# A change to a kernel

A Trainium2 kernel in raw Bass. Each change is traced through the code before it is run; then its result is given, and at the end why.

## The inputs

From the reference program:

~~~python
D_MODEL = 1024
BATCH = 1
SEQ = 512
DEPTH = 2
DEC_BATCH = 8
DEC_SEQ = 4
PAST_LEN = 256
PAGE_SIZE = 128
HEAD_DIM = 64
ROPE_THETA = 10000.0
A_HEADS = 8
A_KV_HEADS = 2
IDX_HEADS = 4
IDX_DIM = 64
A_TOPK_MAX = 256
A_WIDTH = A_HEADS * HEAD_DIM
B_WIDTH = D_MODEL // 2
CONV_W = 3
C_HEADS = 16
C_KV_HEADS = 4
C_WIDTH = C_HEADS * HEAD_DIM
CMP_BLOCK = 32
CMP_STRIDE = 16
SLC_BLOCK = 64
SLC_TOPN = 16
WINDOW = 512
D_FF = ((8 * D_MODEL + 3 * 256 - 1) // (3 * 256)) * 256
LN_EPS = 1e-5
ALPHA = (2 * DEPTH) ** 0.25
BETA = (8 * DEPTH) ** -0.25
Q_BLOCK = 128
N_AB = (DEPTH + 1) // 2
N_C = DEPTH // 2
AB_SIZES = (A_WIDTH, A_KV_HEADS * HEAD_DIM, A_KV_HEADS * HEAD_DIM, IDX_HEADS * IDX_DIM, IDX_DIM, IDX_HEADS,
            B_WIDTH, B_WIDTH, B_WIDTH)
AB_IN = sum(AB_SIZES)
AB_SPLITS = tuple(int(s) for s in np.cumsum(AB_SIZES)[:-1])
C_SIZES = (C_WIDTH,) + (C_KV_HEADS * HEAD_DIM,) * 6 + (3 * C_HEADS,)
C_IN = sum(C_SIZES)
F32 = jnp.float32
~~~

The reference program's inputs, by name, type and shape:

~~~text
x_prompt: float32 [1, 512, 1024]
x_sample: float32 [8, 4, 1024]
cache_a_k: float32 [1, 20, 128, 2, 64]
cache_a_v: float32 [1, 20, 128, 2, 64]
cache_a_ik: float32 [1, 20, 128, 64]
state_b_conv: float32 [1, 8, 2, 512]
cache_c_cmp_k: float32 [1, 20, 128, 4, 64]
cache_c_cmp_v: float32 [1, 20, 128, 4, 64]
cache_c_slc_k: float32 [1, 20, 128, 4, 64]
cache_c_slc_v: float32 [1, 20, 128, 4, 64]
state_c_win_k: float32 [1, 8, 256, 4, 64]
state_c_win_v: float32 [1, 8, 256, 4, 64]
page_table: int32 [8, 2]
ab_w_in: float32 [1, 1024, 2628]
ab_conv_w: float32 [1, 3, 512]
ab_w_out: float32 [1, 1024, 1024]
c_w_in: float32 [1, 1024, 2608]
c_cmp_pe_k: float32 [1, 32, 64]
c_cmp_w1_k: float32 [1, 32, 64, 64]
c_cmp_w2_k: float32 [1, 64, 64]
c_cmp_pe_v: float32 [1, 32, 64]
c_cmp_w1_v: float32 [1, 32, 64, 64]
c_cmp_w2_v: float32 [1, 64, 64]
c_w_out: float32 [1, 1024, 1024]
ffn_w_gate: float32 [2, 1024, 2816]
ffn_w_up: float32 [2, 1024, 2816]
ffn_w_down: float32 [2, 2816, 1024]
ln1_g: float32 [2, 1024]
ln1_b: float32 [2, 1024]
ln2_g: float32 [2, 1024]
ln2_b: float32 [2, 1024]
~~~

## The kernel

This version passes the check below. Parts that the changes do not touch are left out, as marked.

~~~python
from contextlib import ExitStack
import numpy as np
import concourse.bass as bass
from concourse import mybir
ALU = mybir.AluOpType
ACT = mybir.ActivationFunctionType
AX_X = mybir.AxisListType.X
F32 = mybir.dt.float32
F32R = mybir.dt.float32r
BF16 = mybir.dt.bfloat16
I32 = mybir.dt.int32
P = 128
D = 1024
KT = D // P
SEQ = 512
NB = SEQ // P
# ... lines 17 to 24 left out
HD = 64
FF = 2816
FT = FF // P
KCH = FT // 2
# ... lines 29 to 78 left out
CONST, AT = constants()
# ... lines 80 to 92 left out
    c.xT = sb("xT", [P, KT, T])
    c.x_sum, c.sq_sum, c.shift = (sb(n, [P, T]) for n in ("x_sum", "sq_sum", "shift"))
    c.eps = sb("eps", [P, 1])
    c.x_hi = sb("x_hi", [P, KT, T], F32R)
    c.x_lo = sb("x_lo", [P, KT, T], F32R)
# ... lines 98 to 101 left out
    c.ps = ctx.enter_context(nc.psum_tensor("ps", [P, 8, 512], F32))
# ... lines 103 to 107 left out
    def sem(signal):
        c.sems.append(c.nc.alloc_semaphore(name=f"{tag}_{signal}"))
        return c.sems[-1]
# ... lines 111 to 120 left out
class Ahead:
    def __init__(self, c, sem, units, scale=1.0):
        self.c, self.units, self.scale = c, units, scale
        self.raw_in = [sem("ahead_raw0"), sem("ahead_raw1")]
        self.hi_made = sem("ahead_hi")
# ... lines 126 to 130 left out
    def wait_raw(self, eng, slot):
        eng.wait_ge(self.raw_in[slot], 16 * len(self.units[slot][0]))
    def split_hi(self, act, slot):
        self.wait_raw(act, slot)
        split_hi(self.c, act, slot, self.units[slot][1], self.scale).then_inc(self.hi_made, 1)
# ... lines 136 to 142 stand in the diff
            cols = slice(h * HALF, (h + 1) * HALF)
            out = c.ps[:, 2 * slot + h, 0:HALF]
            pe.matmul(out, c.w_hi[:, slot, k, :], c.x_hi[:, k, cols], start=k == 0, stop=False)
            pe.matmul(out, c.w_hi[:, slot, k, :], c.x_lo[:, k, cols], start=False, stop=False)
            last = pe.matmul(out, c.w_lo[:, slot, k, :], c.x_hi[:, k, cols], start=False, stop=k == KT - 1)
        return last
    for k in range(KT):
        start.wait_tile(pe, k)
        first = products(0, k)
        if k < SHARED:
# ... lines 153 to 156 left out
def pe_unit(c, pe, slot, kt, k0, x_hi, x_lo, bank, start, stop):
    halves_of = [(c.ps[:, bank + h, 0:HALF], slice(h * HALF, (h + 1) * HALF)) for h in range(2)]
    for k in range(kt):
        first, end = start and k == 0, stop and k == kt - 1
# ... lines 161 to 167 left out
def split_hi(c, act, slot, kt, scale=1.0):
    return act.activation(c.w_hi[:, slot, 0:kt, :], c.w_raw[:, slot, 0:kt, :], ACT.Copy, scale=scale)
def split_lo(c, dve, slot, kt, scale=1.0):
    if scale != 1.0:
        return dve.scalar_tensor_tensor(c.w_lo[:, slot, 0:kt, :], c.w_raw[:, slot, 0:kt, :], scale,
                                        c.w_hi[:, slot, 0:kt, :].bitcast(F32), ALU.mult, ALU.subtract)
    return dve.tensor_tensor(c.w_lo[:, slot, 0:kt, :], c.w_raw[:, slot, 0:kt, :],
                             c.w_hi[:, slot, 0:kt, :].bitcast(F32), ALU.subtract)
# ... lines 176 to 183 left out
class Load:
    early = 0
# ... lines 186 to 189 left out
        self.ident_in, self.const_in, self.ln_in, self.turned, self.evac, self.hi, self.ln_t, self.ln_e = (sem(s) for s in
            ("ident_in", "const_in", "ln_in", "turned", "evac", "x_hi_set", "ln_turned", "ln_evac"))
        self.lo = [sem("x_lo_set_dve"), sem("x_lo_set_pool")]
# ... lines 193 to 221 left out
    def dve(self, dve, split):
        c = self.c
        for k in range(KT):
            dve.wait_ge(self.turned, k + 1)
            b0 = 2 + 2 * (k % 3)
            dve.tensor_copy(c.xT[:, k, 0:SEQ], c.ps[:, b0, :])
            dve.tensor_copy(c.xT[:, k, SEQ:T], c.ps[:, b0 + 1, 0:TS]).then_inc(self.evac, 1)
            if k % 2 == 1:
                self.low(dve, k - 1)
            if k in (4, 6):
                split((k - 4) // 2)
        dve.wait_ge(self.const_in, 16)
# ... lines 234 to 242 left out
    def act(self, act, split):
        for k in range(KT):
            act.wait_ge(self.evac, k + 1)
            act.activation(self.c.x_hi[:, k, :], self.c.xT[:, k, :], ACT.Copy).then_inc(self.hi, 1)
            if k in (3, 5):
                split((k - 3) // 2)
# ... lines 249 to 263 left out
def keep_running(c, pe, bank, n):
    for i in range(n):
        pe.matmul(c.ps[:, bank + i % 2, 0:HALF], c.k("mean"), c.const[:, 0:HALF], start=True, stop=True)
class Moments:
# ... lines 268 to 314 left out
    def sum_sq(self, eng, n):
# ... lines 316 to 319 left out
        eng.tensor_tensor(c.sq_sum[:, :], c.sq_sum[:, :], self.sq[:, n % 2, :], ALU.add).then_inc(self.sq_summed, 1)
# ... lines 321 to 332 left out
    def pe_moments(self, pe):
        keep_running(self.c, pe, MEAN, 3)
# ... lines 335 to 338 left out
class Norm:
    early = 2
    def __init__(self, c, sem, tmp, which):
        self.c, self.which = c, which
        sb = lambda n: tmp.enter_context(c.nc.sbuf_tensor(f"norm{which}_{n}", [TOK, CHUNKS], F32))
# ... lines 344 to 350 stand in the diff
    sync_late = sync
    def pe_late(self, eng, bank):
        pass
    dve_late = pe_late
    def pe(self, pe):
# ... lines 356 to 360 left out
        for i in range(CHUNKS):
            h, o = i // 4, i % 4 * TOK
# ... lines 363 to 369 stand in the diff
        dve.wait_ge(self.m2_set, 1)
        dve.tensor_tensor(self.var[:, :], e2, self.m2[:, :], ALU.subtract).then_inc(self.var_set, 1)
        def centre(k):
            dve.tensor_tensor(halves(c.xT[:, k, :]), halves(c.xT[:, k, :]), c.ps[:, MEAN:MEAN + 2, 0:HALF], ALU.subtract).then_inc(self.centred, 1)
        def scale(k):
            dve.wait_ge(self.spread, 1)
            dve.wait_ge(self.centred, k + 1)
            dve.scalar_tensor_tensor(halves(c.xT[:, k, :]), halves(c.xT[:, k, :]), c.ln_gb[:, self.which, 0, k:k + 1],
                                     c.ps[:, ROOT:ROOT + 2, 0:HALF], ALU.mult, ALU.mult).then_inc(self.scaled, 1)
# ... lines 379 to 420 stand in the diff
    def __init__(self, c, projT, iw, sel, score, best, table, kikT, v_old):
        self.c, self.projT, self.iw, self.sel, self.score, self.best = c, projT, iw, sel, score, best
        self.table, self.kikT, self.v_old = table, kikT, v_old
        self.jobs = [(qb, h) for qb in range(1, NB) for h in range(4)]
        first = [sum((q + 1) * P for q in range(1, qb)) for qb in range(1, NB + 1)]
        self.scores = [score[:, first[i]:first[i + 1]] for i in range(NB - 1)]
        self.relu = [c.sq_sum[:, 0:SEQ], c.shift[:, 0:SEQ]]
    def begin(self, sem, swapped, summed, unit_used):
        self.swapped, self.rope_summed, self.unit_used = swapped, summed, unit_used
# ... lines 430 to 433 left out
    def pe(self, pe, n):
# ... lines 435 to 440 left out
        for j in self.jobs_at(n):
            qb, h = self.jobs[j]
# ... lines 443 to 447 left out
            rows, keys = rows_of(h % 2), (qb + 1) * P
            pe.matmul(c.ps[:, 6 + j % 2, 0:keys], self.projT[rows, 4 + h // 2, qb * P:(qb + 1) * P],
                      self.projT[rows, 7, 0:keys], start=True, stop=True).then_inc(self.scored, 1)
    def act(self, act, n):
        for j in self.jobs_at(n):
            keys = (self.jobs[j][0] + 1) * P
            act.wait_ge(self.scored, j + 1)
            if j >= 2:
                act.wait_ge(self.mixed, j - 1)
            act.activation(self.relu[j % 2][:, 0:keys], self.c.ps[:, 6 + j % 2, 0:keys], ACT.Relu, scale=SCALE).then_inc(self.relud, 1)
    def dve(self, dve, n):
        c, iw = self.c, self.iw
        if n == 0:
            self.linked = Linked(dve, self.link)
            self.taking = take_best(dve, self.linked, self.scores, [self.best[:, i, :] for i in range(NB - 1)], TOPK_P)
        if n == self.SCORES - 1:
            dve.wait_ge(self.iw_turned, 1)
            dve.tensor_scalar(iw[:, 0:NB, :], c.ps[:, 6, :].rearrange("p (b n) -> p b n", b=NB)[:, :, 0:4], 0.5, None, ALU.mult)
            dve.tensor_scalar(iw[0:TS, NB, :], c.ps[0:TS, 7, 0:4], 0.5, None, ALU.mult).then_inc(self.iw_set, 1)
            dve.wait_ge(self.iw_set, 1)
        for j in self.jobs_at(n):
            qb, h = self.jobs[j]
            x, relu = self.scores[qb - 1], self.relu[j % 2][:, 0:(qb + 1) * P]
            dve.wait_ge(self.relud, j + 1)
            if h == 0:
                dve.tensor_scalar(x, relu, iw[:, qb, 0:1], None, ALU.mult).then_inc(self.mixed, 1)
            else:
                dve.wait_ge(self.mixed, j)
                dve.scalar_tensor_tensor(x, relu, iw[:, qb, h:h + 1], x, ALU.mult, ALU.add).then_inc(self.mixed, 1)
        if n == self.TAKE:
            dve.wait_ge(self.mixed, len(self.jobs))
            for qb in range(1, NB):
                own = self.scores[qb - 1][:, qb * P:(qb + 1) * P]
                self.linked(dve.scalar_tensor_tensor(own, c.k("causal"), BIG, own, ALU.mult, ALU.add))
        if n >= self.TAKE:
            for _ in range(self.STEPS):
                next(self.taking, None)
# ... lines 485 to 504 left out
def stage_in_proj(c, name, begin, w, n_q, rope_slabs, plain_slabs, projT, index=None):
    nc = c.nc
    block, sem = stage(c, name)
# ... lines 508 to 515 left out
    raw_loaded = [sem("raw0"), sem("raw1")]
    hi_made, lo_made, unit_used = sem("hi_made"), sem("lo_made"), sem("unit_used")
    swapped, cosed, sined, summed = sem("swapped"), sem("cosed"), sem("sined"), sem("summed")
    with ExitStack() as tmp:
# ... lines 520 to 524 left out
        loads = []
# ... lines 526 to 528 left out
        with block as blk:
            @blk.sync
            def _(sp):
                start.sync(sp)
                for n, slab in enumerate(slabs):
# ... lines 534 to 537 left out
                    if n >= 2:
                        sp.wait_ge(hi_made, n - 1)
                        sp.wait_ge(lo_made, n - 1)
                    load_unit(c, sp, n % 2, slab_pieces(w, slab), raw_loaded[n % 2])
# ... lines 542 to 545 left out
                    index.pool(pool)
            def psum_of(n):
                return c.ps[:, 2 * (n % n_banks):2 * (n % n_banks) + 2, 0:HALF]
# ... lines 549 to 560 stand in the diff
                        hi(n + 1)
                    if index:
                        index.act(act, n)
                    act.wait_ge(unit_used, n + 1)
                    if is_rope[n]:
# ... lines 566 to 568 left out
                        for qd in range(4):
                            o = 32 * (qd ^ 1)
                            last = act.activation(halves(swap[32 * qd:32 * qd + 32, r % 2, :]),
                                                  psum_of(n)[o:o + 32], ACT.Copy)
                        last.then_inc(swapped, 1)
                    else:
                        act.activation(halves(projT[:, place[n], :]), psum_of(n), ACT.Copy).then_inc(swapped, 1)
            @blk.vector
            def _(dve):
                def lo(n):
# ... lines 579 to 585 stand in the diff
                    if 2 <= n + 1 < len(slabs):
                        lo(n + 1)
                    if index:
                        index.dve(dve, n)
                    if is_rope[n]:
# ... lines 591 to 596 left out
                        dve.tensor_tensor(out, out, swap[:, r % 2, :], ALU.add).then_inc(summed, 1)
# ... lines 598 to 600 left out
            def _(pe):
                start.pe(pe)
                pe.wait_ge(lo_made, 2)
                for last in pe_first_pair(c, pe, start):
                    last.then_inc(unit_used, 1)
                start.pe_late(pe, 6)
                for n in range(2, len(slabs)):
                    pe.wait_ge(lo_made, n + 1)
# ... lines 609 to 613 left out
                    pe_unit(c, pe, n % 2, KT, 0, c.x_hi, c.x_lo, 2 * (n % n_banks), True, True).then_inc(unit_used, 1)
def stage_out_proj(c, name, w, row_of, following):
    block, sem = stage(c, name)
    raw_loaded = [sem("raw0"), sem("raw1")]
    hi_made, lo_made, unit_used, added = sem("hi_made"), sem("lo_made"), sem("unit_used"), sem("added")
    ahead = Ahead(c, sem, following)
    PS = lambda n: 2 * (n % 3)
    with ExitStack() as tmp:
        moments = Moments(c, sem, tmp, name, added)
        with block as blk:
            @blk.sync
            def _(sp):
                for n in range(2, KT + 2):
                    sp.wait_ge(hi_made, n - 1)
                    sp.wait_ge(lo_made, n - 1)
                    if n < KT:
# ... lines 630 to 635 stand in the diff
                act.sem_inc(hi_made, 2)
                for n in range(KT):
                    if 2 <= n + 1 < KT:
                        act.wait_ge(raw_loaded[(n + 1) % 2], 16 * n_piece * ((n + 1) // 2))
                        act.wait_ge(unit_used, n)
                        split_hi(c, act, (n + 1) % 2, KT).then_inc(hi_made, 1)
                    if n == KT - 1:
                        act.wait_ge(unit_used, KT - 1)
                        ahead.split_hi(act, 0)
                    if n == 1:
                        moments.act_level(act)
# ... lines 647 to 654 stand in the diff
                def lo(n):
                    dve.wait_ge(hi_made, n + 1)
                    split_lo(c, dve, n % 2, KT).then_inc(lo_made, 1)
                dve.sem_inc(lo_made, 2)
                for n in range(KT):
                    if 2 <= n + 1 < KT:
                        lo(n + 1)
                    if n == KT - 1:
                        ahead.split_lo(dve, 0)
                    dve.wait_ge(unit_used, n + 1)
                    if n >= 2:
                        dve.wait_ge(moments.moved, n + 1)
                    dve.scalar_tensor_tensor(halves(c.xT[:, n, :]), halves(c.xT[:, n, :]), ALPHA,
# ... lines 668 to 674 stand in the diff
            @blk.tensor
            def _(pe):
                for n in range(KT):
                    pe.wait_ge(lo_made, n + 1)
                    if n >= 3:
                        pe.wait_ge(added, n - 2)
                    pe_unit(c, pe, n % 2, KT, 0, c.x_hi, c.x_lo, PS(n), True, True).then_inc(unit_used, 1)
# ... lines 682 to 684 left out
def stage_ffn_up(c, layer, begin, h_hi, h_lo):
    nc = c.nc
    wg, wu = c.dram["ffn_w_gate"][layer], c.dram["ffn_w_up"][layer]
    block, sem = stage(c, "up")
    g_raw, u_raw = sem("gate_raw_in"), sem("up_raw_in")
    g_hi, u_hi, g_lo, u_lo = sem("gate_hi"), sem("up_hi"), sem("gate_lo"), sem("up_lo")
    g_used, u_used = sem("gate_used"), sem("up_used")
    ahead = Ahead(c, sem, [(down_pieces(c.dram["ffn_w_down"][layer], s, slice(0, P)), KCH) for s in range(2)])
    silu, prod, h_top, h_rest = sem("silu"), sem("prod"), sem("h_top"), sem("h_rest")
    with ExitStack() as tmp:
# ... lines 695 to 697 left out
        with block as blk:
            @blk.sync
            def _(sp):
                start.sync(sp)
                with sp.Fori(1, FT) as f:
# ... lines 703 to 705 left out
                    sp.wait_ge(u_lo, f)
                    load_unit(c, sp, 1, up_pieces(wu, cols), u_raw)
                sp.wait_ge(g_lo, FT)
                sp.wait_ge(u_lo, FT)
                ahead.load(sp)
            @blk.scalar
            def _(act):
                def gate_hi(f):
# ... lines 714 to 722 stand in the diff
                    if not first:
                        act.wait_ge(prod, f)
                    act.activation(halves(act_g[:, :]), c.ps[:, 0:2, 0:HALF], ACT.Silu).then_inc(silu, 1)
                def top(f):
                    act.wait_ge(prod, f + 1)
# ... lines 728 to 735 stand in the diff
                top(0)
                with act.Fori(1, FT - 1) as f:
                    gate_hi(f + 1)
                    gate_act(f)
                    up_hi(f + 1)
                    top(f)
                gate_act(FT - 1)
                ahead.split_hi(act, 0)
                top(FT - 1)
                ahead.split_hi(act, 1)
            @blk.vector
            def _(dve):
                def gate_lo(f):
                    dve.wait_ge(g_hi, f + 1)
                    split_lo(c, dve, 0, KT).then_inc(g_lo, 1)
                def up_lo(f):
                    dve.wait_ge(u_hi, f + 1)
                    split_lo(c, dve, 1, KT).then_inc(u_lo, 1)
                def mul(f, first=False):
                    if not first:
                        dve.wait_ge(h_rest, f)
                    dve.wait_ge(silu, f + 1)
                    dve.wait_ge(u_used, f + 1)
                    dve.tensor_tensor(halves(h_f[:, :]), halves(act_g[:, :]), c.ps[:, 2:4, 0:HALF], ALU.mult).then_inc(prod, 1)
                def low(f):
                    dve.wait_ge(h_top, f + 1)
                    at = bass.ds(f, 1)
# ... lines 763 to 770 stand in the diff
                    up_lo(f + 1)
                    low(f)
                tile(0, True)
                with dve.Fori(1, FT - 1) as f:
                    tile(f)
                ahead.split_lo(dve, 0)
                mul(FT - 1)
                low(FT - 1)
                ahead.split_lo(dve, 1)
# ... lines 780 to 783 left out
            def _(pe):
                def tile(f):
                    pe.wait_ge(g_lo, f + 1)
                    pe.wait_ge(silu, f)
                    pe_unit(c, pe, 0, KT, 0, c.x_hi, c.x_lo, 0, True, True).then_inc(g_used, 1)
                    pe.wait_ge(u_lo, f + 1)
                    pe.wait_ge(prod, f)
                    pe_unit(c, pe, 1, KT, 0, c.x_hi, c.x_lo, 2, True, True).then_inc(u_used, 1)
                start.pe(pe)
                pe.wait_ge(g_lo, 1)
                pe.wait_ge(u_lo, 1)
                for last, used in zip(pe_first_pair(c, pe, start), (g_used, u_used)):
                    last.then_inc(used, 1)
                with pe.Fori(1, FT) as f:
                    tile(f)
def stage_ffn_down(c, layer, h_hi, h_lo, following, scale):
    wd = c.dram["ffn_w_down"][layer]
    block, sem = stage(c, "down")
    raw = [sem("raw_a_in"), sem("raw_b_in")]
    hi = [sem("hi_a"), sem("hi_b")]
    lo = [sem("lo_a"), sem("lo_b")]
    used = [sem("used_a"), sem("used_b")]
    added = sem("added")
    ahead = Ahead(c, sem, following, scale) if following else None
    with ExitStack() as tmp:
        moments = Moments(c, sem, tmp, f"down{layer}", added)
        with block as blk:
# ... lines 811 to 814 left out
            def _(sp):
                for n in range(1, KT):
                    for s in range(2):
                        sp.wait_ge(lo[s], n)
                        load_unit(c, sp, s, down_pieces(wd, s, slice(n * P, (n + 1) * P)), raw[s])
                if ahead:
# ... lines 821 to 826 stand in the diff
                act.sem_inc(hi[1], 1)
                for n in range(1, KT + 1):
                    if n < KT:
                        for s in range(2):
                            act.wait_ge(raw[s], 16 * n)
                            act.wait_ge(used[s], n)
                            split_hi(c, act, s, KCH).then_inc(hi[s], 1)
                    elif ahead:
                        act.wait_ge(used[0], KT)
                        ahead.split_hi(act, 0)
                    if n == 2:
                        moments.act_level(act)
# ... lines 839 to 847 stand in the diff
                def split(n, s):
                    dve.wait_ge(hi[s], n + 1)
                    split_lo(c, dve, s, KCH).then_inc(lo[s], 1)
                dve.sem_inc(lo[0], 1)
                dve.sem_inc(lo[1], 1)
                for n in range(KT):
                    if n + 1 < KT:
                        split(n + 1, 0)
                    elif ahead:
                        ahead.split_lo(dve, 0)
                    dve.wait_ge(used[1], n + 1)
# ... lines 859 to 861 left out
                    x = halves(c.xT[:, n, :])
                    dve.scalar_tensor_tensor(x, x, ALPHA, c.ps[:, bank:bank + 2, 0:HALF], ALU.mult, ALU.add).then_inc(added, 1)
                    if n + 1 < KT:
# ... lines 865 to 872 stand in the diff
                    pe.wait_ge(lo[0], n + 1)
                    if not first:
                        pe.wait_ge(added, n - 1)
                    pe_unit(c, pe, 0, KCH, 0, h_hi, h_lo, bank, True, False).then_inc(used[0], 1)
                    pe.wait_ge(lo[1], n + 1)
                    pe_unit(c, pe, 1, KCH, KCH, h_hi, h_lo, bank, False, True).then_inc(used[1], 1)
# ... lines 879 to 883 left out
                    tile(n + 1, 2)
                moments.pe_moments(pe)
# ... lines 886 to 892 stand in the diff
        with block as blk:
            @blk.tensor
            def _(pe):
                start.pe(pe)
# ... lines 897 to 903 stand in the diff
                        pe.transpose(c.ps[:, b0, b * P:(b + 1) * P], c.xT[:, k, b * P:(b + 1) * P], c.k("ident"))
                    pe.transpose(c.ps[0:TS, b0 + 1, 0:P], c.xT[:, k, SEQ:T], c.k("ident")).then_inc(turned, 1)
# ... lines 906 to 925 stand in the diff
                sp.wait_ge(out, 16 * KT)
def stage_rows(c, name, projT, items, fetch=None):
    nc = c.nc
    block, sem = stage(c, name)
    turned, evac_p, evac_s = sem("turned"), sem("evac_p"), sem("evac_s")
    n_ring = min(4, len(items))
    out = [sem(f"out{i}") for i in range(n_ring)]
    with ExitStack() as tmp:
        ring = tmp.enter_context(nc.sbuf_tensor(f"{name}_rows", [P, n_ring, NB + 1, P], F32))
        dst = [ring[:, n % n_ring] if keep is None else keep for n, (_, keep, _) in enumerate(items)]
        sent, before = [0] * n_ring, []
# ... lines 937 to 939 left out
        with block as blk:
            @blk.tensor
            def _(pe):
                for n, (slab, _, _) in enumerate(items):
                    if n >= 3:
                        pe.wait_ge(evac_p, n - 2)
                        pe.wait_ge(evac_s, n - 2)
# ... lines 947 to 991 left out
def stage_attend(c, name, groups, ahead_units=None, fetch=None):
    nc = c.nc
    block, sem = stage(c, name)
    scored, peaked, scaled, exped, turned, valued = (sem(s) for s in
# ... lines 996 to 999 left out
    ahead = Ahead(c, sem, ahead_units) if ahead_units else None
# ... lines 1001 to 1014 left out
    with ExitStack() as tmp:
# ... lines 1016 to 1018 left out
        peak, shift, total, total1, inv, weight = (sb(n, [P, n_t]) for n in
            ("peak", "shift", "total", "total1", "inv", "weight"))
        rows = c.x_sum[:, 0:2 * P].rearrange("p (g n) -> p g n", g=2)
# ... lines 1022 to 1157 left out
        self.hi, self.lo = [], []
# ... lines 1159 to 1169 left out
    def fill_lo(self, eng, made, a, b, done=None):
        for dst, src, hi, n in self.lo[a:b]:
# ... lines 1172 to 1183 left out
        self.gate, self.group, self.mover, self.first, self.last = gate, group, mover, first, last
# ... lines 1185 to 1193 left out
def stage_attend_prompt(c, name, tiles, leaf, n_groups, late=None, fetch=None, weave=None):
    nc = c.nc
    block, sem = stage(c, name)
    scored, peaked, exped, inverted, normed, turned, valued = (sem(s) for s in
# ... lines 1198 to 1212 left out
    with ExitStack() as tmp:
# ... lines 1214 to 1223 left out
        with block as blk:
# ... lines 1225 to 1296 left out
            def _(dve):
# ... lines 1298 to 1323 left out
                done = 0
# ... lines 1325 to 1353 left out
            def _(act):
                copy = lambda out, in_: act.activation(out, in_, ACT.Copy)
                done = 0
                for j in range(n_t + VALUE_P + 2):
                    if j < n_t:
# ... lines 1359 to 1362 left out
                        else:
                            if j >= n_prob:
                                act.wait_ge(turned, j - n_prob + 1)
# ... lines 1366 to 1372 left out
                    while done < n_groups and group_end[done] <= j - VALUE_P:
                        act.wait_ge(valued, through(group_end[done]))
                        copy(leaf(done)(c.x_hi), OB(done)).then_inc(top, 1)
                        done += 1
class Linked:
    def __init__(self, eng, link):
        self.eng, self.link, self.count = eng, link, 0
    def __call__(self, ins):
        self.count += 1
        ins.then_inc(self.link, 1)
        self.eng.wait_ge(self.link, self.count)
# ... lines 1384 to 1390 stand in the diff
                pair = 4 * a + i
                for b, (q, keys, value, bias, gate, mover) in enumerate(branches):
                    for side in range(2):
                        t = Rows((qb + 1) * P, side, q(pair, side, qb), keys(a, side), bias(qb),
                                 [(k, value(a, side, k)) for k in range(qb + 1)], gate(pair, side, qb), n_groups,
# ... lines 1396 to 1399 left out
                leaves.append(lambda x, pair=pair, qb=qb: x[:, pair, qb * P:(qb + 1) * P])
# ... lines 1401 to 1403 left out
def take_best(dve, linked, scores, bests, n_take):
    n, sem, start = len(scores), linked.link, linked.count
    done = 0
# ... lines 1407 to 1410 left out
    def after_own():
        if done >= n:
            dve.wait_ge(sem, start + done - n + 1)
# ... lines 1414 to 1431 left out
    block, sem = stage(c, "prepare")
# ... lines 1433 to 1543 left out
def stage_index_sample(c, projT, iw_rows, ikT, score, q_blk):
    nc = c.nc
    block, sem = stage(c, "index_s")
    q_set, scored, relud, mixed, picked, link = (sem(s) for s in ("q_set", "scored", "relud", "mixed", "picked", "link"))
    mix_set = sem("mix_set")
    with ExitStack() as tmp:
# ... lines 1550 to 1555 left out
        with block as blk:
            @blk.vector
            def _(dve):
# ... lines 1559 to 1562 left out
                for side in range(2):
                    rows = slice(side * HD, side * HD + HD)
# ... lines 1565 to 1623 left out
PHASES = CMP_S // 2
def pair_slots(c, projT):
    flat = lambda x: x.rearrange("p k n -> p (k n)")
    early = [c.const[:, AT["cos"][0] + i * SEQ:AT["cos"][0] + (i + 1) * SEQ] for i in range(2)]
    early += [c.x_sum[:, 0:SEQ], flat(c.w_raw[:, 1, :, :])[:, KCH * P - SEQ:KCH * P]]
    return early + [projT[:, 16 + i, 0:SEQ] for i in range(4)]
def fetch_pair(c, eng, table, step, slot, pages=range(NPAGE)):
# ... lines 1631 to 1642 left out
def stage_compress(c, projT, k_cmpT, v_cmp_p, v_cmp_s, stacks, table, slots, n_early, pe_rows, w2d, gates):
    nc = c.nc
    block, sem = stage(c, "compress")
# ... lines 1646 to 1650 left out
    turned, stacked = sem("turned"), sem("stacked")
# ... lines 1652 to 1658 left out
    COLS = OLD + 4 * DEC_B * (PAST // CMP_S)
# ... lines 1660 to 1666 left out
    with ExitStack() as tmp:
        sb = lambda n, s, dt=F32: tmp.enter_context(nc.sbuf_tensor(n, s, dt))
        x_hi = sb("cp_line_hi", [P, PHASES, COLS], F32R)
        x_lo = sb("cp_line_lo", [P, PHASES, COLS], F32R)
# ... lines 1671 to 1689 left out
        with block as blk:
# ... lines 1691 to 1728 left out
            def _(pe):
                pe.transpose(pe_cols, pe_rows[:, :], c.k("ident")[0:2 * PAIRS, 0:2 * PAIRS]).then_inc(pe_t, 1)
                for tag in range(2):
                    for n in range(tag * DEC_B, (tag + 1) * DEC_B):
# ... lines 1733 to 1735 left out
                        loads = n // n_ring + (n % n_ring >= n_early)
# ... lines 1737 to 1766 left out
            def _(dve):
# ... lines 1768 to 1774 left out
                def add(tag):
# ... lines 1776 to 1779 left out
                for tag in range(2):
                    w_low(tag)
                    if tag:
                        dve.wait_ge(line_hi_set, 5)
                        linked(dve.memset(q_blk[:, :, :, :, :, :], 0.0))
                        for side in range(2):
                            rows = rows_of(side)
# ... lines 1787 to 1814 left out
            def _(act):
# ... lines 1816 to 1818 left out
                def shift(tag):
                    act.wait_ge(hid, tag + 1)
                    if tag:
                        act.wait_ge(summed, 2)
                    for i, (a, b) in enumerate(cuts):
                        copy(h_shift[:, a:b - 1], c.ps[HD:P, i, 1:b - a]).then_inc(shifted, 1)
# ... lines 1825 to 2109 left out
def stage_keys(c, name, table, half, slots, ksT, kwT):
    nc = c.nc
    block, sem = stage(c, name)
    n_ring = len(slots)
    land = [sem(f"land{i}") for i in range(n_ring)]
    turned = sem("turned")
    evac = [sem("evac_dve"), sem("evac_act")]
# ... lines 2117 to 2170 left out
def kernel(**inputs):
# ... lines 2172 to 2175 left out
    for name in INPUTS:
        a = np.ascontiguousarray(inputs[name])
        arrays[f"in_{name}"] = a
        dram[name] = nc.dram_tensor(f"in_{name}", a.shape, mybir.dt.from_np(a.dtype), kind="ExternalInput").ap()
    arrays["in_const"] = CONST
    dram["const"] = nc.dram_tensor("in_const", CONST.shape, F32, kind="ExternalInput").ap()
    for name, shape in OUTPUTS.items():
        dram[name] = nc.dram_tensor(f"out_{name}", shape, F32, kind="ExternalOutput").ap()
# ... lines 2184 to 2186 left out
~~~

## The check

Each version is built for the chip and then run in the instruction-level simulator with its race detector on. The run must end, and the outputs must be finite and agree with the reference within bounds. A version can fail by a data race, a semaphore race, a deadlock, NaN or inf, wrong values, a read of memory that it has not written, or a refusal by the build. The simulator fills memory that was never written with NaN and refuses most reads of bytes that still belong to an earlier tile.

## Change 1, to the kernel above

~~~diff
--- before.py
+++ after.py
@@ -136,7 +136,7 @@
     def split_lo(self, dve, slot):
         dve.wait_ge(self.hi_made, slot + 1)
         split_lo(self.c, dve, slot, self.units[slot][1], self.scale)
-SHARED = 5
+SHARED = 3
 def pe_first_pair(c, pe, start):
     def products(slot, k):
         for h in range(2):
@@ -344,7 +344,7 @@
         self.m2, self.var, self.std, self.rstd = (sb(n) for n in ("m2", "var", "std", "rstd"))
         self.m2_set, self.var_set, self.mean_set, self.centred, self.rooted, self.inverted, self.spread, self.scaled = (
             sem(s) for s in ("m2_set", "var_set", "mean_set", "centred", "rooted", "inverted", "spread", "scaled"))
-        self.hi, self.lo = sem("x_hi_set"), sem("x_lo_set")
+        self.hi, self.lo = sem("x_hi_set"), [sem("x_lo_set_dve"), sem("x_lo_set_pool")]
         self.done = sem("x_done")
     def sync(self, sp):
         pass
@@ -363,7 +363,7 @@
             last = pe.matmul(c.ps[:, ROOT + h, o:o + TOK], self.rstd[:, i:i + 1].broadcast_to([TOK, P]), c.k("ident")[0:TOK, 0:TOK],
                              start=i % 4 == 0, stop=i % 4 == 3, skip_group_check=True)
         last.then_inc(self.spread, 1)
-        keep_running(c, pe, 0, 2)
+        keep_running(c, pe, 0, 5)
     def dve(self, dve, split=None):
         c = self.c
         e2 = c.ps[0:TOK, STAT, CHUNKS:2 * CHUNKS]
@@ -379,42 +379,52 @@
         dve.wait_ge(self.rooted, 1)
         dve.reciprocal(self.rstd[:, :], self.std[:, :]).then_inc(self.inverted, 1)
         dve.wait_ge(self.mean_set, 1)
-        for k in range(4):
-            centre(k)
-        scale(0)
+        centre(0)
+        if split:
+            split(1)
+        centre(1)
         for k in range(KT):
-            if k + 1 < KT:
-                scale(k + 1)
-            if split:
+            scale(k)
+            if k + 2 < KT:
+                centre(k + 2)
+            if split and k % 2 == 0:
                 self.low(dve, k)
-            if k + 4 < KT:
-                centre(k + 4)
     def low(self, dve, k):
         c = self.c
         dve.wait_ge(self.hi, k + 1)
         dve.scalar_tensor_tensor(c.x_lo[:, k, :], c.xT[:, k, :], c.ln_gb[:, self.which, 1, k:k + 1],
-                                 c.x_hi[:, k, :].bitcast(F32), ALU.add, ALU.subtract).then_inc(self.lo, 1)
+                                 c.x_hi[:, k, :].bitcast(F32), ALU.add, ALU.subtract).then_inc(self.lo[0], 1)
     def wait_tile(self, pe, k):
-        pe.wait_ge(self.lo, k + 1)
+        pe.wait_ge(self.lo[k % 2], k // 2 + 1)
     def pool(self, pool):
-        pass
-    def act(self, act, split=None):
+        c = self.c
+        for k in range(1, KT, 2):
+            pool.wait_ge(self.done, k // 2 + 1)
+            pool.tensor_tensor(c.x_lo[:, k, :], c.xT[:, k, :], c.x_hi[:, k, :].bitcast(F32), ALU.subtract).then_inc(self.lo[1], 1)
+    def act(self, act, split=None, behind=None):
         c = self.c
         act.activation(self.m2[:, :], c.ps[0:TOK, STAT, 0:CHUNKS], ACT.Square).then_inc(self.m2_set, 1)
         act.wait_ge(self.var_set, 1)
         act.activation(self.std[:, :], self.var[:, :], ACT.Sqrt, bias=c.eps[0:TOK, :]).then_inc(self.rooted, 1)
+        if split:
+            split(1)
         shift = lambda out, k: act.activation(out, c.xT[:, k, :], ACT.Identity, bias=c.ln_gb[:, self.which, 1, k:k + 1])
         if split:
             for k in range(KT):
                 act.wait_ge(self.scaled, k + 1)
                 shift(c.x_hi[:, k, :], k).then_inc(self.hi, 1)
-            for k in range(KT):
+                if k % 2 == 1:
+                    act.wait_ge(self.hi, k + 1)
+                    shift(c.xT[:, k, :], k).then_inc(self.done, 1)
+            for k in range(0, KT, 2):
                 self.wait_tile(act, k)
                 shift(c.xT[:, k, :], k).then_inc(self.done, 1)
         else:
             for k in range(KT):
                 act.wait_ge(self.scaled, k + 1)
                 shift(c.xT[:, k, :], k).then_inc(self.done, 1)
+                if behind and 1 <= k <= KT // 2:
+                    behind(k - 1)
 class Index:
     FIRST = [4, 5, 9, 7]
     SCORES, TAKE, STEPS = 5, 11, 9
@@ -549,12 +559,13 @@
             @blk.scalar
             def _(act):
                 def hi(n):
-                    act.wait_ge(raw_loaded[n % 2], loads[n])
+                    if n >= start.early:
+                        act.wait_ge(raw_loaded[n % 2], loads[n])
                     if n >= 2:
                         act.wait_ge(unit_used, n - 1)
                     split_hi(c, act, n % 2, KT, scale_of(n)).then_inc(hi_made, 1)
                 if start.early:
-                    act.sem_inc(hi_made, 2)
+                    act.sem_inc(hi_made, 1)
                 start.act(act, hi)
                 for n in range(len(slabs)):
                     if 2 <= n + 1 < len(slabs):
@@ -579,7 +590,7 @@
                     dve.wait_ge(hi_made, n + 1)
                     split_lo(c, dve, n % 2, KT, scale_of(n)).then_inc(lo_made, 1)
                 if start.early:
-                    dve.sem_inc(lo_made, 2)
+                    dve.sem_inc(lo_made, 1)
                 start.dve(dve, lo)
                 start.dve_late(dve, 6)
                 for n in range(len(slabs)):
@@ -630,6 +641,7 @@
                         load_unit(c, sp, n % 2, row_of(w, slice(n * P, (n + 1) * P)), raw_loaded[n % 2])
                     else:
                         ahead.load_slot(sp, n - KT)
+                ahead.wait_raw(sp, 1)
             n_piece = len(row_of(w, slice(0, P)))
             @blk.scalar
             def _(act):
@@ -647,8 +659,6 @@
                         moments.act_square(act, 0)
                     if n:
                         moments.act_square(act, n)
-                act.wait_ge(unit_used, KT)
-                ahead.split_hi(act, 1)
                 moments.act_ready(act)
             @blk.vector
             def _(dve):
@@ -668,7 +678,6 @@
                                              c.ps[:, PS(n):PS(n) + 2, 0:HALF], ALU.mult, ALU.add).then_inc(added, 1)
                     moments.dve_after_add(dve, n)
                 moments.dve_last_sums(dve)
-                ahead.split_lo(dve, 1)
             @blk.gpsimd
             def _(pool):
                 moments.pool_sums(pool)
@@ -714,9 +723,10 @@
                     act.wait_ge(g_raw, 16 * f)
                     act.wait_ge(g_used, f)
                     split_hi(c, act, 0, KT).then_inc(g_hi, 1)
-                def up_hi(f):
-                    act.wait_ge(u_raw, 16 * f)
-                    act.wait_ge(u_used, f)
+                def up_hi(f, first=False):
+                    if not first:
+                        act.wait_ge(u_raw, 16 * f)
+                        act.wait_ge(u_used, f)
                     split_hi(c, act, 1, KT).then_inc(u_hi, 1)
                 def gate_act(f, first=False):
                     act.wait_ge(g_used, f + 1)
@@ -728,8 +738,7 @@
                     act.activation(h_hi[:, bass.ds(f, 1), :], h_f[:, :].rearrange("p (a n) -> p a n", a=1),
                                    ACT.Copy).then_inc(h_top, 1)
                 act.sem_inc(g_hi, 1)
-                act.sem_inc(u_hi, 1)
-                start.act(act, True)
+                start.act(act, lambda n: up_hi(0, True))
                 gate_hi(1)
                 gate_act(0, True)
                 up_hi(1)
@@ -763,8 +772,7 @@
                     dve.tensor_tensor(h_lo[:, at, :], h_f[:, :].rearrange("p (a n) -> p a n", a=1),
                                       h_hi[:, at, :].bitcast(F32), ALU.subtract).then_inc(h_rest, 1)
                 dve.sem_inc(g_lo, 1)
-                dve.sem_inc(u_lo, 1)
-                start.dve(dve, True)
+                start.dve(dve, lambda n: up_lo(0))
                 def tile(f, first=False):
                     gate_lo(f + 1)
                     mul(f, first)
@@ -821,6 +829,7 @@
                     for s in range(2):
                         sp.wait_ge(lo[s], KT)
                         ahead.load_slot(sp, s)
+                    ahead.wait_raw(sp, 1)
             @blk.scalar
             def _(act):
                 act.sem_inc(hi[0], 1)
@@ -839,9 +848,6 @@
                         moments.act_square(act, 0)
                     if n >= 2:
                         moments.act_square(act, n - 1)
-                if ahead:
-                    act.wait_ge(used[1], KT)
-                    ahead.split_hi(act, 1)
                 moments.act_ready(act)
             @blk.vector
             def _(dve):
@@ -865,8 +871,6 @@
                         split(n + 1, 1)
                     moments.dve_after_add(dve, n)
                 moments.dve_last_sums(dve)
-                if ahead:
-                    ahead.split_lo(dve, 1)
             @blk.tensor
             def _(pe):
                 def tile(n, bank, first=False):
@@ -886,7 +890,12 @@
 def stage_store(c, begin):
     nc = c.nc
     block, sem = stage(c, "store")
-    turned, evac, evac_s, out = sem("turned"), sem("evac"), sem("evac_s"), sem("out")
+    turned, evac_act, evac_dve, evac_s, out = (sem(s) for s in ("turned", "evac_act", "evac_dve", "evac_s", "out"))
+    def wait_evac(eng, n):
+        if n <= KT // 2:
+            eng.wait_ge(evac_act, n)
+        else:
+            eng.wait_ge(evac_dve, n - KT // 2)
     with ExitStack() as tmp:
         y = tmp.enter_context(nc.sbuf_tensor("y_nat", [P, NB + 1, D], F32))
         start = begin(sem, tmp)
@@ -897,7 +906,7 @@
                 for k in range(KT):
                     pe.wait_ge(start.done, k + 1)
                     if k >= 2:
-                        pe.wait_ge(evac, k - 1)
+                        wait_evac(pe, k - 1)
                         pe.wait_ge(evac_s, k - 1)
                     b0 = 2 * (k % 2)
                     for b in range(NB):
@@ -906,20 +915,24 @@
             @blk.vector
             def _(dve):
                 start.dve(dve)
-                for k in range(KT):
+                for k in range(KT // 2, KT):
                     dve.wait_ge(turned, k + 1)
-                    dve.tensor_copy(y[:, 0:NB, k * P:(k + 1) * P], c.ps[:, 2 * (k % 2), :].rearrange("p (b n) -> p b n", b=NB)).then_inc(evac, 1)
+                    dve.tensor_copy(y[:, 0:NB, k * P:(k + 1) * P], c.ps[:, 2 * (k % 2), :].rearrange("p (b n) -> p b n", b=NB)).then_inc(evac_dve, 1)
             @blk.scalar
             def _(act):
-                start.act(act)
-                for k in range(KT):
+                def rows(k):
                     act.wait_ge(turned, k + 1)
+                    if k < KT // 2:
+                        act.activation(y[:, 0:NB, k * P:(k + 1) * P], c.ps[:, 2 * (k % 2), :].rearrange("p (b n) -> p b n", b=NB), ACT.Copy).then_inc(evac_act, 1)
                     act.activation(y[0:TS, NB, k * P:(k + 1) * P], c.ps[0:TS, 2 * (k % 2) + 1, 0:P], ACT.Copy).then_inc(evac_s, 1)
+                start.act(act, behind=rows)
+                for k in range(KT // 2, KT):
+                    rows(k)
             @blk.sync
             def _(sp):
                 for i in range(KT // 2):
                     cols = slice(2 * i * P, 2 * (i + 1) * P)
-                    sp.wait_ge(evac, 2 * i + 2)
+                    wait_evac(sp, 2 * i + 2)
                     sp.dma_start(c.dram["y_prompt"][0][:, cols].rearrange("(b p) d -> p b d", p=P), y[:, 0:NB, cols]).then_inc(out, 16)
                     sp.wait_ge(evac_s, 2 * i + 2)
                     sp.dma_start(c.dram["y_sample"].rearrange("b t d -> (b t) d")[:, cols], y[0:TS, NB, cols]).then_inc(out, 16)
@@ -1384,7 +1397,7 @@
 def prompt_tiles(sections, branches, short=None):
     tiles, n_groups, n_short, leaves = [], 0, 0, []
     for a in range(sections):
-        for qb in reversed(range(NB)):
+        for qb in range(NB):
             if short:
                 tiles.append(short[0](a, qb))
             for i in range(4):
~~~

### Trace

1. Hunks in order.
 - `SHARED` 5→3: products per slot, banks 0-3.
 - `Norm.lo` becomes two semaphores.
 - `keep_running(c, pe, 0, 2)` becomes 5: banks 0, 1.
 - `Norm.dve`: order of `centre`, `scale`, `low`, plus `split(1)`.
 - `wait_tile`, `pool`, `act`: odd tiles of `x_lo` move to GpSimd; `done` order changes; `behind` is added.
 - `stage_in_proj`: the raw wait is skipped for n < `start.early`; `sem_inc` 2→1.
 - `stage_out_proj`, `stage_ffn_down`: slot 1's split is removed, `ahead.wait_raw(sp, 1)` added.
 - `stage_ffn_up`: `up_hi(0, True)` and `up_lo(0)` replace the `sem_inc` on `u_hi`, `u_lo`.
 - `stage_store`: `evac` splits into `evac_act` and `evac_dve`.
 - `prompt_tiles`: `qb` ascends.

2. `SHARED`. Tiles 0..2 give both slots' products, and the rest of slot 1 comes in left-out lines 153-156. The start flag is `k == 0` and the stop flag `k == KT - 1` per slot, so neither depends on `SHARED`, provided the unprinted tail runs from `SHARED`.

3. `keep_running` with 5 writes banks 0,1,0,1,0. It follows the `spread` increment. Could a reader still hold bank 0 or 1? The two calls of the old code already wrote both banks at that point, and the later writers (`products`, store transposes) are PE instructions. The Trainium skill's TensorE page states that matmuls start and complete in program order. No reader of banks 0, 1 can start before a later PE increment.

4. `Norm.dve` by hand. `centre(0)`, split, `centre(1)` leave `centred` at 2. Trip k=0: `scale(0)` needs centred 1; `centre(2)`; `low(0)` needs hi 1. Trip k=3: `scale(3)` needs centred 4, issued as `centre(3)` in trip 1; then `centre(5)`. Trip 5 issues `centre(7)`; trip 7 runs `scale(7)` on centred 8. All eight tiles are centred and scaled once.

5. Can ACT and DVE lock? ACT trip k waits for `scaled` k+1, which DVE issues before `low(k)`. DVE's `low(k)` waits for `hi` k+1, which ACT issues right after. ACT's odd wait `hi` k+1 is its own preceding increment. No cycle.

6. `done` with split: tiles 1,3,5,7 give 1..4, then 0,2,4,6 give 5..8. Pool waits `k // 2 + 1`: k=1→1, k=3→2, k=5→3, k=7→4. Each count is met by exactly that odd tile, all from ACT, whose queue is strict FIFO. Pool reads `xT[k]` (shifted) and `x_hi[k]`, and their difference is the same remainder that `low` forms with its ADD of the bias. Operands are SBUF only, legal for GpSimd.

7. In-place hazards on `xT`. Odd k: ACT overwrites after `hi` k+1, so its own read is complete, and DVE never runs `low` on odd k. Even k: ACT waits `lo[0]` ≥ k//2+1, after `low(k)`: k=0→1, k=6→4. PE's `wait_tile` uses the same pairs; k=7 needs `lo[1]` 4. Who calls `start.pool`? The callers' lines (542-545 and 780-783) are left out; the old `Norm.pool` existed as a stub beside `Load`'s `x_lo_set_pool`, so the hook belongs to the interface, but the ffn call is not visible. `stage_store` does not split and needs no Pool.

8. PE banks 4 and up in `stage_in_proj`, unit 2: might it overwrite MEAN or ROOT while DVE reads? `pe_first_pair` waits for tile 7: `lo[1]`=4 follows `done`=4, which follows `scaled`=8. By then every `centre` and `scale` has finished.

9. Slot 1's split in `stage_in_proj`. `hi(1)`: 1 >= 2 is false, so no raw wait; n<2, so no unit wait; `hi_made` 1→2. `lo(1)` waits 2, giving `lo_made` 2; PE waits for 2. SP's slab 2 waits for 1 (slot 0, split earlier), slab 3 for 2, now after the real reads of `w_raw` slot 1. Has the raw data landed? `ahead.wait_raw(sp, 1)` waits 16 times the piece count before the previous block ends; full counts mean landed, as the Trainium skill says on DMA. For `Load`, early is 0 and both waits stay.

10. `w_hi` slot 1 is rewritten in the next stage: the removed `act.wait_ge(unit_used, KT)` and `used[1]` guarded PE's reads. The write now lies past the end of the block holding those matmuls. The block's closing synchronisation is not printed, but handing `x_hi` and slot 0 across stages depends on it too. In `stage_out_proj` and `stage_ffn_down` the remaining `ahead` wait on `hi_made` needs only 1.

11. `split(1)` placement: ACT runs it after `rooted`, DVE after `mean_set` and `centre(0)`. PE's wait for slot 1 stands after `start.pe`, so `inverted`, `spread` and `mean_set` do not depend on the split.

12. `stage_ffn_up`: ACT `up_hi(0, True)` gives `u_hi` 1; `up_lo(0)` gives `u_lo` 1; PE waits `u_lo` 1; SP at f=1 waits `u_lo` 1 before reloading slot 1. f=1: `up_hi(1)` needs `u_raw` 16 and `u_used` 1. `tile(f)` reaches `u_lo` f+2, and the last trip FT-2 gives FT, which SP awaits. Counts match.

13. `stage_store`. `behind` runs at k=1..4: `rows(0..3)`. `rows(0)` needs `turned` 1, which needs `done` 1, already issued. PE k=2 needs `evac_act` 1 and `evac_s` 1 from `rows(0)`; `rows(2)` comes at k=3 after `done` 4. PE k=5 needs `evac_act` 4. PE k=6 needs n=5: `evac_dve` 1 and `evac_s` 5; PE k=7, `evac_dve` 2. DVE covers tiles 4..7. SP: n=2,4 on ACT; 6,8 become `evac_dve` 2,4. At tile 4 DVE reads bank 0 while ACT reads bank 1, so no collision. The ACT copy's input is P×4×128 and its output matches.

14. `prompt_tiles`: order of `qb`. Keys, bias, `k in range(qb + 1)`, leaf and group number travel together in each tile, with the count unchanged. Does the pipeline assume decreasing widths? The visible ACT loop uses `group_end[done] <= j - VALUE_P`, counted in tiles. The PE and DVE bodies and `late`, `fetch`, `weave` are left out; nothing printed depends on direction.

15. Could another user touch `w_raw` slot 1 while its raw data waits? `pair_slots` names columns from tile 7 on, but its fetches serve compress, after the C projection. No printed line loads it between.

16. Forecast: no printed line yields a fault. The riskiest new access is Pool's read of odd `xT`, closed by `pool.wait_ge(self.done, k // 2 + 1)` with odd tiles done first. Remaining doubt lies in the hidden attend body and the gpsimd callers. A pass is expected.

Verdict before the run: it passes the check (chance of passing: 80 in 100).

### Result

The version passed the check.

## Why change 1 passed

A near version failed with a semaphore race:

~~~text
SemaphoreRace: DVE (I-15773) increments semaphore 101:store21_evac from 4 to 5 and is not ordered after SP (I-15828)'s wait for it >= 4, which can be met by Activation (I-15805) (incremented it to 4) and also by this update: on hardware the wait may pass after either.
~~~

From that version to this one (the hunks that bear on the fault; 18 others are left out):

~~~diff
--- before.py
+++ after.py
@@ -889,5 +891,10 @@
     nc = c.nc
     block, sem = stage(c, "store")
-    turned, evac, evac_s, out = sem("turned"), sem("evac"), sem("evac_s"), sem("out")
+    turned, evac_act, evac_dve, evac_s, out = (sem(s) for s in ("turned", "evac_act", "evac_dve", "evac_s", "out"))
+    def wait_evac(eng, n):
+        if n <= KT // 2:
+            eng.wait_ge(evac_act, n)
+        else:
+            eng.wait_ge(evac_dve, n - KT // 2)
     with ExitStack() as tmp:
         y = tmp.enter_context(nc.sbuf_tensor("y_nat", [P, NB + 1, D], F32))
@@ -900,5 +907,5 @@
                     pe.wait_ge(start.done, k + 1)
                     if k >= 2:
-                        pe.wait_ge(evac, k - 1)
+                        wait_evac(pe, k - 1)
                         pe.wait_ge(evac_s, k - 1)
                     b0 = 2 * (k % 2)
@@ -911,5 +918,5 @@
                 for k in range(KT // 2, KT):
                     dve.wait_ge(turned, k + 1)
-                    dve.tensor_copy(y[:, 0:NB, k * P:(k + 1) * P], c.ps[:, 2 * (k % 2), :].rearrange("p (b n) -> p b n", b=NB)).then_inc(evac, 1)
+                    dve.tensor_copy(y[:, 0:NB, k * P:(k + 1) * P], c.ps[:, 2 * (k % 2), :].rearrange("p (b n) -> p b n", b=NB)).then_inc(evac_dve, 1)
             @blk.scalar
             def _(act):
@@ -917,5 +924,5 @@
                     act.wait_ge(turned, k + 1)
                     if k < KT // 2:
-                        act.activation(y[:, 0:NB, k * P:(k + 1) * P], c.ps[:, 2 * (k % 2), :].rearrange("p (b n) -> p b n", b=NB), ACT.Copy).then_inc(evac, 1)
+                        act.activation(y[:, 0:NB, k * P:(k + 1) * P], c.ps[:, 2 * (k % 2), :].rearrange("p (b n) -> p b n", b=NB), ACT.Copy).then_inc(evac_act, 1)
                     act.activation(y[0:TS, NB, k * P:(k + 1) * P], c.ps[0:TS, 2 * (k % 2) + 1, 0:P], ACT.Copy).then_inc(evac_s, 1)
                 start.act(act, behind=rows)
@@ -926,5 +933,5 @@
                 for i in range(KT // 2):
                     cols = slice(2 * i * P, 2 * (i + 1) * P)
-                    sp.wait_ge(evac, 2 * i + 2)
+                    wait_evac(sp, 2 * i + 2)
                     sp.dma_start(c.dram["y_prompt"][0][:, cols].rearrange("(b p) d -> p b d", p=P), y[:, 0:NB, cols]).then_inc(out, 16)
                     sp.wait_ge(evac_s, 2 * i + 2)
~~~

The change splits the store copies: ACT copies tiles 0 to 3 and DVE tiles 4 to 7. PE may transpose tile 4 once `wait_evac(pe, 3)`, `evac_s` 3 and `start.done` 5 are met. In ACT's trip k=4 `done` reaches 5 before `behind(3)`, which is `rows(3)`. So DVE's copy of tile 4 is not ordered after ACT's copy of tile 3.

In the near version both engines increment one `evac`. SP's wait for 4 is meant for tiles 0 to 3, but 0, 1, 2 and 4 could also meet it, and the DMA of `cols` for tiles 2 and 3 would then read unfinished tile 3. The message names this pair: Activation's increment to 4, DVE's from 4 to 5.

Here each semaphore has one incrementing engine, and `wait_evac` picks it: n up to 4 waits on `evac_act`; n of 5 to 8 on `evac_dve` as 1 to 4. SP waits `evac_act` 2 and 4, then `evac_dve` 2 and 4. The rule behind the message, for a `>=` wait and increments of 1 as here: an increment that the wait does not count must be ordered after the wait or after the increments that the wait counts. The kernel before the change copied all eight prompt tiles on DVE, so `evac` had one incrementing engine.

`Norm.lo` is split the same way: `lo[0]` by DVE, `lo[1]` by Pool.

On a chip. No chip run of this version is shown, and a pass in the simulator leaves that open.

The trace in hindsight. The forecast was right. Step 13 decided it: it maps SP's counts 2, 4 to `evac_act` and 6, 8 to `evac_dve` 2, 4, and its counts recount correctly. It never asked whether tile 4's DVE copy can pass tile 3's ACT copy, so it gave the counts without the reason for two semaphores; step 16 put the riskiest access at Pool's read instead. Steps 2, 7, 10, 14 and 15 rested on left-out lines: the slot 1 tail, the `start.pool` callers, the block end, the attend bodies and the later `w_raw` fetches. The pass settles those doubts for the simulator only.

To carry over. When copies counted by one semaphore are divided between two engines, check whether the second engine's first increment can come before the first engine's last; if so, a wait on the shared count may not say which tiles are done.
